# A change to a kernel

A Trainium2 kernel in raw Bass. Each change is traced through the code before it is run; then its result is given, and at the end why.

## The inputs

From the reference program:

~~~python
D_MODEL = 1024
BATCH = 1
SEQ = 2048
DEPTH = 1
D_MIX = D_MODEL
ATTN_WIDTH = D_MIX // 2
SSM_WIDTH = D_MIX - ATTN_WIDTH
QK_NOPE_DIM = 128
QK_ROPE_DIM = 64
V_HEAD_DIM = 128
N_ATTN_HEADS = ATTN_WIDTH // V_HEAD_DIM
Q_RANK = D_MODEL // 4
KV_RANK = D_MODEL // 8
ROPE_THETA = 10000.0
Q_BLOCK = 128
SSM_GROUP_CH = 16
SSM_GROUPS = SSM_WIDTH // SSM_GROUP_CH
SSM_STATE = 64
DT_MIN = 1e-3
DT_MAX = 1e-1
EPS = 1e-6
SPLITS = (Q_RANK, KV_RANK, QK_ROPE_DIM, ATTN_WIDTH, SSM_WIDTH, SSM_WIDTH)
D_IN = sum(SPLITS)
CTX_LEN = 256
GRID_W = 64
HEAD_DIM = 64
ATTN_HEADS = 8
ATTN_KV_HEADS = 2
GQA_GROUP = ATTN_HEADS // ATTN_KV_HEADS
RET_HEADS = 4
RET_QK_DIM = 64
RET_V_DIM = 128
ATTN_WIDTH_2 = ATTN_HEADS * HEAD_DIM
RET_WIDTH = RET_HEADS * RET_V_DIM
MIX_WIDTH = ATTN_WIDTH_2 + RET_WIDTH
PROJ_SIZES = (ATTN_WIDTH_2, ATTN_KV_HEADS * HEAD_DIM, ATTN_KV_HEADS * HEAD_DIM,
              RET_HEADS * RET_QK_DIM, RET_HEADS * RET_QK_DIM, RET_WIDTH, RET_WIDTH)
N_GROUPS = 4
def setup_inputs(seed=0):
    out = dict(first_inputs(seed))
    for name, value in second_inputs(seed + 1).items():
        if name != "x":
            out[name + "_2"] = value
    return out
def setup_inputs(seed=0):
    import zlib
    import numpy as np
    out = dict(_drawn_inputs(seed))
    spreads = {}
    factors = {'s5_lam_re': 64.0,
     'b_glu': 8.0,
     'ctx_2': 4.735,
     'c_ctx_2': 4.066,
     'b_ada_2': 6.044,
     'norm1_g_2': 5.173,
     'attn_q_norm_2': 8.0,
     'attn_k_norm_2': 8.0,
     'ret_gn_g_2': 8.0,
     'ret_gn_b_2': 8.0,
     'norm2_g_2': 4.031,
     'moe_b_grp_2': 8.0,
     'moe_b_exp_2': 27.973}
    for name, (base, spread) in spreads.items():
        noise = np.random.default_rng([zlib.crc32(name.encode()), seed]).standard_normal(out[name].shape)
        drawn = base * np.exp(spread * noise) if base else spread * noise
        out[name] = jnp.asarray(drawn.astype(out[name].dtype))
    for name, factor in factors.items():
        out[name] = (out[name] * factor).astype(out[name].dtype)
    return out
~~~

## The kernel

This version passes the check below. Parts that the changes do not touch are left out, as marked.

~~~python
import math
from contextlib import ExitStack
import numpy as np
import concourse.bass as bass
from concourse import mybir
F32 = mybir.dt.float32
I32 = mybir.dt.int32
U32 = mybir.dt.uint32
F32R = mybir.dt.float32r
ALU = mybir.AluOpType
ACT = mybir.ActivationFunctionType
AX_X = mybir.AxisListType.X
ds = bass.ds
P = 128
BANK = 512
DM = 1024
KC = DM // P
SEQ = 2048
NT = SEQ // P
EPS = 1e-6
QR, KVR, RD = 256, 128, 64
# ... lines 22 to 24 left out
SM = SW // P
# ... lines 26 to 28 left out
NCH = SEQ // T8
NG, GC, NS = 32, 16, 64
# ... lines 31 to 35 left out
def bcast(ap, shape):
    return ap.to_broadcast(shape)
class Tile:
    def __init__(self, i, b, n):
        self.i, self.b, self.n, self.first = i, b, n, isinstance(i, int) and i == 0
    def before(self):
        return Tile(self.i - 1, 1 - self.b, self.n if self.b else self.n - 1)
    def tokens(self):
        return ds(self.i * P, P)
def tile_at(i):
    return Tile(i, i % 2, i // 2)
def tiles(eng, n, body, last=1):
    body(tile_at(0))
    turns = (n - 1 - last) // 2
    assert 1 + 2 * turns + last == n
    with eng.Fori(0, turns) as j:
        body(Tile(2 * j + 1, 1, j))
        body(Tile(2 * j + 2, 0, j + 1))
    for i in range(n - last, n):
        body(tile_at(i))
# ... lines 56 to 81 left out
    def sb(self, name, shape, dt=F32):
        return self.ctx.enter_context(self.nc.sbuf_tensor(f"{self.stage}_{name}", shape, dt))
    def ps(self, name, shape=(P, BANK), dt=F32):
# ... lines 85 to 88 left out
def in_turn(eng, sem):
    n = [0]
    def do(ins):
        n[0] += 1
        ins.then_inc(sem, 1)
        eng.wait_ge(sem, n[0])
    return do
# ... lines 96 to 113 left out
        loaded, step, reduced, done = (k.sem(n) for n in ("pos_loaded", "rope_step", "rope_reduced", "rope_done"))
# ... lines 115 to 134 left out
def project_1(nc, I, D, C, cos1, sin1):
    with ExitStack() as ctx:
# ... lines 137 to 142 left out
        square = k.sb("square", [P, DM])
# ... lines 144 to 157 left out
        ssq, std, rstd = ([k.sb(f"{n}{b}", [P, 1]) for b in range(2)] for n in ("ssq", "std", "rstd"))
# ... lines 159 to 165 left out
        S = {n: k.sem(n) for n in names}
# ... lines 167 to 170 left out
            def wait(sem, value):
                sp.wait_ge(sem, value)
                sp.sem_inc(S["sp_turn"], 1)
# ... lines 174 to 201 left out
            def tile(t):
                if not (isinstance(t.i, int) and t.i >= NT - 2):
                    wait(S["hT_ps"], 2 * t.i + 2)
                    load_x(t.i + 2, t.b)
                store_first(t)
                if not t.first:
                    store_second(t.before())
# ... lines 209 to 344 left out
        def _(dve):
# ... lines 346 to 348 left out
            def rotate(i, src, dst, heads, done):
                shape = [P, heads, half]
                cos = bcast(cos1[:, ds(i, 1), :], shape)
                sin = bcast(sin1[:, ds(i, 1), :], shape)
# ... lines 353 to 418 left out
def attention(nc, C, stage, heads, dv, key_tiles, scale, nope, key_sets, sets_of_head, value_parts, parts_of_head, load_query,
              query_dmas, values, out):
    with ExitStack() as ctx:
# ... lines 422 to 426 left out
        KT = k.sb("KT", [P, nk])
# ... lines 428 to 436 left out
        OB = [k.sb(f"OB{b}", [P, heads * dv]) for b in range(2)]
        top, bias, total, inverse = ([k.sb(f"{n}{b}", [P, 1]) for b in range(2)] for n in ("top", "bias", "total", "inverse"))
# ... lines 439 to 446 left out
        S = {n: k.sem(n) for n in names}
# ... lines 448 to 450 left out
        stored = [k.sem(f"stored{b}") for b in range(2)]
# ... lines 452 to 454 left out
        def before(t, h):
            return (t, h - 1) if h else (t.before(), heads - 1)
# ... lines 457 to 459 left out
        def _(sp):
            wait = waiting_sp(sp, S["sp_turn"])
# ... lines 462 to 476 left out
            def tile(t):
                if not (isinstance(t.i, int) and t.i >= NT - 2):
                    wait(S["q_split"], t.i + 2)
                    load_query(sp, RQ, ds((t.i + 2) * P, P), S["q_loaded"])
                if not t.first:
                    store(t.before())
            def store(t):
                wait(S["o_ready"], (t.i + 1) * heads)
                sp.dma_start(out[t.tokens(), :], OB[t.b][:]).then_inc(stored[t.b], 16)
# ... lines 486 to 508 left out
            def tile(t):
                low_queries(Tile(t.i + 1, 1 - t.b, t.n + t.b))
# ... lines 511 to 568 left out
            def tile(t):
                for h in range(heads):
                    for g in range(banks):
                        scores(t, h, g)
                        if not (t.first and h == 0):
                            of_unit_before(between[g], t, h)
# ... lines 575 to 578 left out
        def _(act):
# ... lines 580 to 585 left out
            def exps(t, h, b):
# ... lines 587 to 590 left out
                for g, m in groups:
                    act.activation(PR[b][:, g * BANK:g * BANK + m * P], pS[:, g, 0:m * P], ACT.Exp, bias=bias[b][:], scale=scale,
                                   accum_out=sums[b][:, g:g + 1]).then_inc(S["p_ready"], 1)
            def tile(t):
                for h in range(heads):
                    if not (t.first and h == 0):
                        move(*before(t, h))
                    exps(t, h, h % 2)
# ... lines 599 to 601 left out
        def _(dve):
# ... lines 603 to 606 left out
            def top_of(t, h, b):
# ... lines 608 to 611 left out
                dve.tensor_scalar(bias[b][:], top[b][:], -scale, None, ALU.mult).then_inc(S["bias_ready"], 1)
# ... lines 613 to 617 left out
            def finish(t, h, b):
                u = unit(t, h)
                dve.wait_ge(S["p_ready"], (u + 1) * banks)
                dve.tensor_reduce(total[b][:], sums[b][:], AX_X, ALU.add).then_inc(S["total_ready"], 1)
                dve.wait_ge(S["total_ready"], u + 1)
                dve.reciprocal(inverse[b][:], total[b][:]).then_inc(S["inverse_ready"], 1)
                dve.wait_ge(S["inverse_ready"], u + 1)
                dve.wait_ge(S["o_ps"], u + 1)
                if h == 0:
                    dve.wait_ge(stored[t.b], 16 * t.n + 16)
                dve.tensor_scalar(OB[t.b][:, h * dv:(h + 1) * dv], pO[:, 0:dv], inverse[b][:], None, ALU.mult).then_inc(S["o_ready"], 1)
# ... lines 629 to 666 left out
            finish(tile_at(NT - 1), heads - 1, 1)
# ... lines 668 to 679 left out
GB = 8
DG = 2 * GB
def s5(nc, I, D, C):
    with ExitStack() as ctx:
        k = Kit(nc, ctx, "s5")
        small = {n: k.sb(n, [P, DG]) for n in """lam_re lam_im log_dt dt mag_arg ang mag mag8 kk sin cos lr lr1 li t1 t2 den fr fi
            sin8 cos8 m1 m2""".split()}
        coef_a, coef_b = k.sb("coef_a", [P, 2 * DG]), k.sb("coef_b", [P, 2 * DG])
        raw = {n: k.sb(n, [P, DG, GC]) for n in ("b_v", "b_u", "c_v", "c_u")}
        d_col = k.sb("d_col", [P, GB])
        X = k.sb("X", [P, GB, NCH])
        TV, TU = (k.sb(n, [P, 2 * DG, T8 + 1, GC]) for n in ("TV", "TU"))
        column = {"Bb": 0, "Cf": GB, "Bf": 2 * GB, "Cb": 3 * GB}
        q1, q2, q3, q4 = (k.sb(f"q{n}", [P, 2 * DG, GC]) for n in range(4))
        WB = k.sb("WB", [P, 2 * DG, P])
        KS = k.sb("KS", [GC, DG, P])
        LF, LB, LL = (k.sb(n, [P, GB, P]) for n in ("LF", "LB", "LL"))
        COS, SIN = k.sb("COS", [P, DG, NCH]), k.sb("SIN", [P, DG, NCH])
        R1, R2 = k.sb("R1", [P, DG, NCH]), k.sb("R2", [P, DG, NCH])
        Y = k.sb("Y", [P, GB, NCH])
        pW = [k.ps(f"pW{b}") for b in range(2)]
# ... lines 701 to 707 stand in the diff
            @block.gpsimd
            def _(pool):
                pool.memset(LF[:], 0.0)
                pool.memset(LB[:], 0.0).then_inc(zeroed, 1)
# ... lines 712 to 717 stand in the diff
                def _(sp):
                    for n in ("lam_re", "lam_im", "log_dt"):
                        sp.dma_start(small[n][:], I[n][:, q, :]).then_inc(S["loaded"], 16)
                    for n in raw:
                        sp.dma_start(raw[n][:], I[n][:, q, :, :]).then_inc(S["loaded"], 16)
                    sp.dma_start(d_col[:], I["d_col"][:, q, :]).then_inc(S["loaded"], 16)
                    for t in range(T8):
                        sp.dma_start(X[t * GC:(t + 1) * GC, :, :], u_view[t, :, ds(q * GB, GB), :]).then_inc(S["x_loaded"], 16)
                    sp.wait_ge(S["loaded"], 128)
                    sp.wait_ge(S["k_moved"], 4)
                    for t in range(T8):
                        rows = slice(t * GC, (t + 1) * GC)
                        sp.dma_start(LF[rows, :, t * GC:P], KS[:, 0:GB, 0:P - t * GC]).then_inc(S["L_dma"], 16)
                        sp.dma_start(LB[rows, :, 0:(t + 1) * GC], KS[:, GB:DG, P - (t + 1) * GC:P]).then_inc(S["L_dma"], 16)
                    sp.wait_ge(S["L_dma"], 256)
                    sp.wait_ge(S["x_loaded"], 128)
                    sp.wait_ge(S["y_moved"], 4)
                    for t in range(T8):
                        sp.dma_start(y_view[t, :, ds(q * GB, GB), :], Y[t * GC:(t + 1) * GC, :, :]).then_inc(S["y_stored"], 16)
                    sp.wait_ge(S["y_stored"], 128)
                @block.vector
                def _(dve):
                    m = {n: small[n][:] for n in small}
                    do = in_turn(dve, S["step"])
                    def tt(out, a, b, op):
                        return do(dve.tensor_tensor(out, a, b, op))
# ... lines 744 to 748 left out
                    reduce_angle(dve, do, m["sin"], m["kk"], m["ang"], False)
                    reduce_angle(dve, do, m["cos"], m["kk"], m["ang"], True)
                    dve.sem_inc(S["reduced"], 1)
                    do(dve.tensor_scalar(raw["b_u"][:], raw["b_u"][:], C["half_sign"][:], None, ALU.mult))
                    F, B = slice(0, GB), slice(GB, DG)
                    def power_0(table, what):
                        at = column[what]
# ... lines 756 to 759 left out
                    dve.wait_ge(S["sines_ready"], 1)
# ... lines 761 to 773 left out
                    tt(m["fi"], m["t1"], m["t2"], ALU.subtract)
                    tt(m["fi"], m["fi"], m["den"], ALU.mult)
                    shape = [P, DG, GC]
                    fr, fi = (bcast(m[n].unsqueeze(2), shape) for n in ("fr", "fi"))
                    a, b = q1[:, 0:DG, :], q2[:, 0:DG, :]
                    tt(a, raw["b_v"][:], fr, ALU.mult)
                    tt(b, raw["b_u"][:], fi, ALU.mult)
                    for what, d in (("Bf", F), ("Bb", B)):
                        tt(power_0(TV, what), a[:, d], b[:, d], ALU.subtract)
# ... lines 783 to 786 left out
                    for what, d, sign in (("Bb", B, 1.0), ("Cf", F, -1.0), ("Bf", F, 1.0), ("Cb", B, -1.0)):
                        at = slice(column[what], column[what] + GB)
                        do(dve.tensor_copy(coef_a[:, at], m["lr"][:, d]))
                        do(dve.tensor_scalar(coef_b[:, at], m["li"][:, d], sign, None, ALU.mult))
                    shape = [P, DG, GC]
                    for n in range(T8):
                        halves = ((slice(0, DG), n, n + 1), (slice(DG, 2 * DG), T8 - n, T8 - n - 1))
                        for cols, old, new in halves:
                            ca, cb = (bcast(x[:, cols].unsqueeze(2), shape) for x in (coef_a, coef_b))
                            dve.tensor_tensor(q1[:, cols], TV[:, cols, old], ca, ALU.mult)
                            dve.tensor_tensor(q2[:, cols], TU[:, cols, old], cb, ALU.mult)
                            dve.tensor_tensor(q3[:, cols], TU[:, cols, old], ca, ALU.mult)
                            last = dve.tensor_tensor(q4[:, cols], TV[:, cols, old], cb, ALU.mult)
                        do(last)
                        for cols, old, new in halves:
                            dve.tensor_tensor(TV[:, cols, new], q1[:, cols], q2[:, cols], ALU.subtract)
# ... lines 803 to 840 stand in the diff
                        dve.tensor_tensor(R2[:, j, :], pX[j % 4][:, NCH:2 * NCH], SIN[:, j, :], ALU.mult).then_inc(S["turned"], 1)
                    dve.wait_ge(S["turned"], DG)
                    tt(R1[:], R1[:], R2[:], ALU.add)
                    for j in range(DG):
                        d = dve.tensor_tensor_scan(R2[:, j, :], bcast(m["mag8"][:, j:j + 1], [P, NCH]), R1[:, j, :], 0.0, ALU.mult, ALU.add)
# ... lines 846 to 853 stand in the diff
                def _(act):
                    act.wait_ge(S["loaded"], 128)
                    act.activation(small["dt"][:], small["log_dt"][:], ACT.Exp).then_inc(S["dt_ready"], 1)
                    act.wait_ge(S["angle_ready"], 1)
                    act.activation(small["mag"][:], small["mag_arg"][:], ACT.Exp)
                    act.activation(small["mag8"][:], small["mag_arg"][:], ACT.Exp, scale=float(T8))
                    act.wait_ge(S["reduced"], 1)
                    act.activation(small["sin"][:], small["sin"][:], ACT.Sin)
                    act.activation(small["cos"][:], small["cos"][:], ACT.Sin).then_inc(S["sines_ready"], 1)
# ... lines 863 to 868 left out
                    for j in range(GB // 2):
                        act.wait_ge(S["y_ps"], j + 1)
                        act.activation(Y[:, 2 * j:2 * j + 2, :].rearrange("p a b -> p (a b)"), pY[j % 2][:], ACT.Copy).then_inc(S["y_moved"], 1)
                @block.tensor
                def _(pe):
# ... lines 874 to 876 left out
                    for j in range(8):
                        if j >= 2:
                            pe.wait_ge(S["w_moved"], j - 1)
                        for jj in range(4):
                            dg = (4 * j + jj) % DG
                            w = eight((TV, TU)[j // 4], "Bf" if dg < GB else "Bb", dg % GB, dg < GB)
                            w = pe.transpose(pW[j % 2][:, jj * P:(jj + 1) * P], w, C["ident"][:])
# ... lines 884 to 898 left out
                    for j in range(DG):
# ... lines 900 to 903 left out
                        pe.matmul(pX[j % 4][:, NCH:2 * NCH], WB[:, DG + j, :], x, start=True, stop=True).then_inc(S["s_ps"], 1)
                    pe.wait_ge(S["L_ready"], 1)
                    pe.wait_ge(S["products_1"], 1)
                    pe.wait_ge(S["products_2"], 1)
                    for g in range(GB):
                        if g % 2 == 0 and g >= 4:
                            pe.wait_ge(S["y_moved"], g // 2 - 1)
# ... lines 911 to 916 left out
                        if g % 2:
                            mm.then_inc(S["y_ps"], 1)
# ... lines 919 to 923 left out
def waiting_sp(sp, turn):
    def wait(sem, value):
        sp.wait_ge(sem, value)
        sp.sem_inc(turn, 1)
    return wait
def mix_1(nc, I, D, C):
    with ExitStack() as ctx:
# ... lines 931 to 944 left out
        yt, yh, y2, th, v, th2, a, sq, thg, tha, junk = (k.sb(n, [P, SM, P]) for n in "yt yh y2 th v th2 a sq thg tha junk".split())
# ... lines 946 to 955 left out
        S = {n: k.sem(n) for n in names}
        loaded, x_loaded, stored = ([k.sem(f"{n}{b}") for b in range(2)] for n in ("loaded", "x_loaded", "stored"))
# ... lines 958 to 960 left out
        def _(sp):
            wait = waiting_sp(sp, S["turn"])
            for b in range(2):
                sp.sem_inc(stored[b], 16)
            def load(t):
                tok, b = t.tokens(), t.b
                sp.dma_start(AO[b][:], D["ao"][tok, :]).then_inc(loaded[b], 16)
                sp.dma_start(GA[b][:], D["ga"][tok, :]).then_inc(loaded[b], 16)
                sp.dma_start(GS[b][:], D["gs"].rearrange("(m p) t -> p m t", p=P)[:, :, tok]).then_inc(loaded[b], 16)
            def load_x(t):
                sp.dma_start(XT[t.b][:], I["x"][t.tokens(), :]).then_inc(x_loaded[t.b], 16)
# ... lines 972 to 980 left out
            def store(t):
                wait(S["x1_ready"], t.i + 1)
                sp.dma_start(D["x1"][t.tokens(), :], X1[t.b][:]).then_inc(stored[t.b], 16)
            def tile(t):
                if not t.first:
                    store(t.before())
                    if not (isinstance(t.i, int) and t.i == NT - 1):
                        nxt = Tile(t.i + 1, 1 - t.b, t.n + t.b)
                        load_x(nxt)
                if not (isinstance(t.i, int) and t.i >= NT - 2):
                    wait(S["cs_ready"], t.i + 1)
                    wait(S["av_ready"], t.i + 1)
                    load(Tile(t.i + 2, t.b, t.n + 1))
# ... lines 994 to 1039 left out
                dve.scalar_tensor_tensor(flat(tha), flat(tha), 1.0, GA[b][:], ALU.add, ALU.mult).then_inc(S["step"], 1)
# ... lines 1041 to 1050 left out
                dve.tensor_tensor(a[:], a[:], thg[:], ALU.mult).then_inc(S["step"], 1)
# ... lines 1052 to 1160 left out
def modulations(nc, I, D, C, M):
    with ExitStack() as ctx:
# ... lines 1163 to 1166 left out
        R = [k.sb(f"R{b}", [P, BANK]) for b in range(2)]
# ... lines 1168 to 1172 left out
        S = {n: k.sem(n) for n in names}
# ... lines 1174 to 1184 left out
        def _(sp):
            wait = waiting_sp(sp, S["turn"])
# ... lines 1187 to 1237 left out
        def _(dve):
# ... lines 1239 to 1247 left out
            def part(p, gate, before):
                for b in range(2):
                    if gate is None:
                        dve.wait_ge(S["cols_ps"], 2 * before + b + 1)
                        bias = bcast(b_col[:, ds(p * KC + 4 * b, 4)].unsqueeze(2), [P, 4, 2])
# ... lines 1253 to 1261 left out
            for n, at in ((0, KC), (1, 4 * KC)):
                scale = mod[:, at:at + KC, :]
# ... lines 1264 to 1267 left out
HA, HKV, HD = 8, 2, 64
# ... lines 1269 to 1275 left out
def project_2(nc, I, D, C, M):
    with ExitStack() as ctx:
# ... lines 1278 to 1280 left out
        cos, sin = k.sb("cos", [P, NT, HD // 2]), k.sb("sin", [P, NT, HD // 2])
        X = [k.sb(f"X{b}", [P, DM]) for b in range(2)]
        HT = [k.sb(f"HT{b}", [P, KC, P]) for b in range(2)]
        junk = k.sb("junk", [P, DM])
# ... lines 1285 to 1295 left out
        ssq, std, rstd = ([k.sb(f"{n}{b}", [P, 1]) for b in range(2)] for n in ("ssq", "std", "rstd"))
# ... lines 1297 to 1301 left out
        S = {n: k.sem(n) for n in names}
        x_loaded, stored = ([k.sem(f"{n}{b}") for b in range(2)] for n in ("x_loaded", "stored"))
# ... lines 1304 to 1313 left out
        def _(sp):
            wait = waiting_sp(sp, S["turn"])
# ... lines 1316 to 1325 left out
            def store(t):
                tok, b, one = t.tokens(), t.b, S["turn"]
                wait(S["g_moved"], t.i + 1)
                wait(S["v_moved"], t.i + 1)
                wait(S["zk_moved"], t.i + 1)
                sp.dma_start(D["va"][tok, :], VA[b][:]).then_inc(stored[b], 16)
                sp.dma_start(D["vr"][tok, :], VR[b][:]).then_inc(stored[b], 16)
                sp.dma_start(D["gr"][tok, :], GR[b][:]).then_inc(stored[b], 16)
                wait(S["kr_moved"], t.i + 1)
                sp.dma_start(D["krt"][tok, :], KR[b][:]).then_inc(stored[b], 16)
                wait(S["tr_moved"], 3 * t.i + 4)
                sp.dma_start(D["qka"].rearrange("(c p) t -> p c t", p=P)[:, :, tok], TA[b][:]).then_inc(stored[b], 16)
                qk = D["qkr"].rearrange("(c p) t -> p c t", p=P)
                sp.dma_start(qk[:, 0:2, tok], TR[b][:, 0:2, :]).then_inc(stored[b], 16)
                sp.dma_start(qk[:, 2:4, tok], TR[b][:, 2:4, :]).then_inc(stored[b], 16)
            def tile(t):
                if not (isinstance(t.i, int) and t.i >= NTT - 2):
                    wait(S["hT_ps"], 2 * t.i + 2)
                    load_x(t.i + 2, t.b, isinstance(t.i, int) and t.i + 2 >= NT)
                if not t.first:
                    store(t.before())
# ... lines 1347 to 1493 left out
def retention(nc, I, D, C):
    with ExitStack() as ctx:
# ... lines 1496 to 1504 left out
        KT = k.sb("KT", [P, NT + NC2, H2])
        KZ = k.sb("KZ", [P, NT + NC2, 2 * H2])
# ... lines 1507 to 1511 left out
        O = k.sb("O", [P, NT, RV])
# ... lines 1513 to 1519 left out
        S = {n: k.sem(n) for n in names}
# ... lines 1521 to 1530 left out
        with nc.Fori(0, HR) as h:
            with nc.Block() as block:
# ... lines 1533 to 1567 left out
                def _(dve):
# ... lines 1569 to 1612 left out
                    for n in range(NT):
                        last = dve.bn_aggr(aggr[:, n, :], stats[:, n, :])
# ... lines 1615 to 1617 left out
                    for n in range(NT):
                        last = dve.tensor_scalar(O[:, n, :], O[:, n, :], aggr[:, n, 0:1], rs[:, n:n + 1], ALU.subtract, ALU.mult)
# ... lines 1620 to 1622 left out
                    dve.scalar_tensor_tensor(O[:], O[:], 0.5, TG[:], ALU.mult, ALU.mult).then_inc(S["out_ready"], 1)
# ... lines 1624 to 1660 left out
NE = NGRP * EPG
# ... lines 1662 to 1665 left out
def mix_2(nc, I, D, C, M):
    with ExitStack() as ctx:
# ... lines 1668 to 1673 left out
        X2 = [k.sb(f"X2{b}", [P, DM]) for b in range(2)]
        XH = [k.sb(f"XH{b}", [P, DM]) for b in range(2)]
        HT = k.sb("HT", [P, KC, P])
        junk = k.sb("junk", [P, DM])
        ssq, std, rstd = (k.sb(n, [P, 1]) for n in ("ssq", "std", "rstd"))
# ... lines 1679 to 1682 left out
        S = {n: k.sem(n) for n in names}
        loaded, x_loaded, stored = ([k.sem(f"{n}{b}") for b in range(2)] for n in ("loaded", "x_loaded", "stored"))
        block = ctx.enter_context(nc.Block())
        @block.sync
        def _(sp):
            wait = waiting_sp(sp, S["turn"])
            for b in range(2):
                sp.sem_inc(stored[b], 32)
            def load(t):
                tok, b = t.tokens(), t.b
                sp.dma_start(CAT[b][:, 0:QA], D["ao2"][tok, :]).then_inc(loaded[b], 16)
                sp.dma_start(CAT[b][:, QA:DM], D["ret"][tok, :]).then_inc(loaded[b], 16)
# ... lines 1695 to 1703 left out
            def store(t):
                wait(S["xh_ready"], t.i + 1)
                sp.dma_start(D["x2"][t.tokens(), :], X2[t.b][:]).then_inc(stored[t.b], 16)
                sp.dma_start(D["h"][t.tokens(), :], XH[t.b][:]).then_inc(stored[t.b], 16)
            def tile(t):
                if not (isinstance(t.i, int) and t.i >= NT - 2):
                    wait(S["ct_ps"], 2 * t.i + 2)
                    load(Tile(t.i + 2, t.b, t.n + 1))
                if not t.first:
                    store(t.before())
                    if not (isinstance(t.i, int) and t.i == NT - 1):
                        load_x(Tile(t.i + 1, 1 - t.b, t.n + t.b))
# ... lines 1716 to 1760 left out
        def _(act):
            def modulate(t):
                if not t.first:
                    act.wait_ge(S["l_ps"], t.i)
                for half in range(2):
                    act.wait_ge(S["h_ps"], 2 * t.i + half + 1)
                    for c in range(4 * half, 4 * half + 4):
                        a = act.activation(HT[:, c, :], pH[half][:, (c % 4) * P:(c % 4 + 1) * P], ACT.Identity,
                                           bias=M["mod"][:, 3 * KC + c, 0:1], scale=M["mod"][:, 4 * KC + c, 0:1])
                    a.then_inc(S["h_ready"], 1)
            def tile(t):
                i, b = t.i, t.b
                for half in range(2):
                    act.wait_ge(S["ct_ps"], 2 * i + half + 1)
                    act.activation(CT[b][:, 4 * half:4 * half + 4, :].rearrange("p a b -> p (a b)"), pT[half][:], ACT.Copy).then_inc(S["ct_ready"], 1)
                if not t.first:
                    modulate(t.before())
                act.wait_ge(S["x2_ready"], i + 1)
                act.activation(junk[:], X2[b][:], ACT.Square, accum_out=ssq[:]).then_inc(S["ssq_done"], 1)
                act.wait_ge(S["ssq_done"], i + 1)
                act.activation(std[:], ssq[:], ACT.Sqrt, bias=C["eps"][:], scale=1 / DM).then_inc(S["std_ready"], 1)
# ... lines 1782 to 1786 left out
            def tile(t):
                i, b = t.i, t.b
                dve.wait_ge(S["m_ps"], i + 1)
                dve.wait_ge(stored[b], 32 * t.n + 32)
                dve.tensor_tensor(X2[b][:], pM[:].rearrange("p a b -> p (a b)"), gate[:], ALU.mult).then_inc(S["gated"], 1)
                dve.wait_ge(S["gated"], i + 1)
                dve.wait_ge(x_loaded[b], 16 * t.n + 16)
                dve.tensor_tensor(X2[b][:], X2[b][:], X1[b][:], ALU.add).then_inc(S["x2_ready"], 1)
                if not t.first:
                    logits(t.before())
                dve.wait_ge(S["std_ready"], i + 1)
                dve.reciprocal(rstd[:], std[:]).then_inc(S["rstd_ready"], 1)
                dve.wait_ge(S["rstd_ready"], i + 1)
                dve.tensor_scalar(XH[b][:], X2[b][:], rstd[:], None, ALU.mult).then_inc(S["xh_ready"], 1)
# ... lines 1801 to 1805 left out
def dispatch(nc, I, D, C, M):
    with ExitStack() as ctx:
# ... lines 1808 to 1815 left out
        within, before, place = (k.sb(n, [P, NT, NE]) for n in ("within", "before", "place"))
        rev4, rev8 = k.sb("rev4", [P, NGRP]), k.sb("rev8", [P, EPG])
        mult, blocks_c = k.sb("mult", [P, NE, NT]), k.sb("blocks_c", [P, NB])
        cnt, nblk, last, start = (k.sb(n, [P, NE]) for n in "cnt nblk last start".split())
# ... lines 1820 to 1828 left out
        S = {n: k.sem(n) for n in names}
# ... lines 1830 to 1850 left out
        def _(dve):
# ... lines 1852 to 1855 left out
            def first_of(out, values, top, rev, scratch, n):
                shape = [P, NT, n]
# ... lines 1858 to 1874 left out
            do(dve.tensor_reduce(s1["m1"][:], sel[:], AX_X, ALU.max))
            first_of(oh1[:], sel[:], s1["m1"][:], rev8, tmp8[:], EPG)
            do(dve.scalar_tensor_tensor(sel2[:], oh1[:], -BIG, sel[:], ALU.mult, ALU.add))
            do(dve.tensor_reduce(s1["m2"][:], sel2[:], AX_X, ALU.max))
# ... lines 1879 to 1922 left out
def experts(nc, I, D, C, M):
    with ExitStack() as ctx:
# ... lines 1925 to 1938 left out
        S = {n: k.sem(n) for n in names}
        g_loaded, u_loaded, d_loaded, i_loaded, x_loaded, stored = ([k.sem(f"{n}{b}") for b in range(2)] for n in
                                                                     ("g_loaded", "u_loaded", "d_loaded", "i_loaded", "x_loaded", "stored"))
# ... lines 1942 to 1947 left out
        def _(sp):
            wait = waiting_sp(sp, S["turn"])
            for b in range(2):
                sp.sem_inc(stored[b], 16)
            def load(t, waits):
                b = t.b
                e = sp.value_load(M["block_expert"][0:1, ds(t.i, 1)], min_val=0, max_val=NE - 1)
                if waits:
                    wait(S["t_ps"], 2 * t.i - 2)
                sp.dma_start(IDX[b][:], D["slots"][ds(t.i * P, P), :]).then_inc(i_loaded[b], 16)
                for W, w, sem, used in ((WG, wg, g_loaded, "g_ps"), (WU, wu, u_loaded, "u_ps"), (WD, wd, d_loaded, "d_ps")):
                    if waits:
                        wait(S[used], t.i - 1)
                    sp.dma_start(W[b][:], w[:, ds(e, 1), :, :].rearrange("p e k n -> p (e k) n")).then_inc(sem[b], 16)
            def store(t):
                wait(S["y_ready"], t.i + 1)
                sp.dma_start(D["yb"][ds(t.i * P, P), :], Y[t.b][:]).then_inc(stored[t.b], 16)
            load(tile_at(0), False)
            load(tile_at(1), False)
            def tile(t):
                if not (isinstance(t.i, int) and t.i >= NB - 2):
                    load(Tile(t.i + 2, t.b, t.n + 1), True)
                store(t)
            def skipped(t):
                wait(S["t_ps"], 2 * t.i + 2)
                sp.sem_inc(i_loaded[t.b], 16)
                for sem, used in ((g_loaded, "g_ps"), (u_loaded, "u_ps"), (d_loaded, "d_ps")):
                    wait(S[used], t.i + 1)
                    sp.sem_inc(sem[t.b], 16)
# ... lines 1977 to 1981 left out
        def _(pool):
            def tile(t):
                pool.wait_ge(i_loaded[t.b], 16 * t.n + 16)
                pool.sem_inc(S["pool_turn"], 1)
                pool.indirect_dma_start(out=XG[t.b][:], out_offset=None, in_=D["h"],
                                        in_offset=bass.IndirectOffsetOnAxis(ap=IDX[t.b][:, 0:1], axis=0)).then_inc(x_loaded[t.b], 16)
            tiles(pool, NB, tile, last=3)
        @block.tensor
        def _(pe):
# ... lines 1991 to 2015 left out
            def tile(t):
                i = t.i
                pe.wait_ge(S["t_ready"], 2 * i + 2)
                if not t.first:
                    pe.wait_ge(S["silu_ready"], i)
                wide(t, pG, WG, g_loaded, "g_ps")
                if not t.first:
                    down(t.before())
                if not (isinstance(i, int) and i == NB - 1):
                    transposed(Tile(i + 1, 1 - t.b, t.n + t.b))
                wide(t, pU, WU, u_loaded, "u_ps")
            def skipped(t):
# ... lines 2028 to 2031 left out
                pe.sem_inc(S["g_ps"], 1)
                pe.wait_ge(S["hh_ready"], i)
                pe.wait_ge(d_loaded[1 - t.b], 16 * t.before().n + 16)
                pe.sem_inc(S["d_ps"], 1)
                pe.wait_ge(x_loaded[nxt.b], 16 * nxt.n + 16)
                pe.sem_inc(S["t_ps"], 2)
                pe.wait_ge(u_loaded[t.b], 16 * t.n + 16)
                pe.sem_inc(S["u_ps"], 1)
# ... lines 2040 to 2042 left out
        def _(act):
            def move(t):
                for half in range(2):
                    act.wait_ge(S["t_ps"], 2 * t.i + half + 1)
                    for c in range(4 * half, 4 * half + 4):
                        a = act.activation(XT[t.b][:, c, :], pT[half][:, (c % 4) * P:(c % 4 + 1) * P], ACT.Identity,
                                           bias=M["mod"][:, 3 * KC + c, 0:1], scale=M["mod"][:, 4 * KC + c, 0:1])
# ... lines 2050 to 2055 left out
            def tile(t):
                i = t.i
                act.wait_ge(S["g_ps"], i + 1)
                if not t.first:
                    act.wait_ge(S["silu_ready"], i)
                act.activation(TH[:], pG[:], ACT.Tanh, scale=0.5).then_inc(S["th_ready"], 1)
                if not t.first:
                    results(t.before())
                if not (isinstance(i, int) and i == NB - 1):
                    move(Tile(i + 1, 1 - t.b, t.n + t.b))
            def skipped(t):
# ... lines 2067 to 2069 left out
                act.sem_inc(S["th_ready"], 1)
                act.wait_ge(stored[before.b], 16 * before.n + 16)
                act.wait_ge(S["d_ps"], t.i)
                act.sem_inc(S["y_ready"], 1)
                act.wait_ge(S["t_ps"], 2 * t.i + 4)
                act.sem_inc(S["t_ready"], 2)
# ... lines 2076 to 2078 left out
        def _(dve):
            def tile(t):
                i, h = t.i, HH[t.b][:].rearrange("p a b -> p (a b)")
                dve.wait_ge(S["th_ready"], i + 1)
                dve.scalar_tensor_tensor(h, TH[:], 1.0, pG[:], ALU.add, ALU.mult).then_inc(S["silu_ready"], 1)
                dve.wait_ge(S["silu_ready"], i + 1)
                dve.wait_ge(S["u_ps"], i + 1)
                dve.scalar_tensor_tensor(h, h, 0.5, pU[:], ALU.mult, ALU.mult).then_inc(S["hh_ready"], 1)
            def skipped(t):
                dve.wait_ge(S["th_ready"], t.i + 1)
                dve.sem_inc(S["silu_ready"], 1)
                dve.wait_ge(S["u_ps"], t.i + 1)
                dve.sem_inc(S["hh_ready"], 1)
            tiles_in_use(dve, NB, in_use, tile, skipped)
def combine(nc, I, D, C, M, out):
    with ExitStack() as ctx:
        k = Kit(nc, ctx, "c")
        gate, final_g = k.sb("gate", [P, DM]), k.sb("final_g", [P, DM])
        IDX = [k.sb(f"IDX{b}", [P, 2], I32) for b in range(2)]
        WT = [k.sb(f"WT{b}", [P, 2]) for b in range(2)]
        Y1 = [k.sb(f"Y1{b}", [P, DM]) for b in range(2)]
# ... lines 2100 to 2106 stand in the diff
        block = ctx.enter_context(nc.Block())
        @block.sync
        def _(sp):
            wait = waiting_sp(sp, S["turn"])
            def load(t):
                sp.dma_start(X2[t.b][:], D["x2"][t.tokens(), :]).then_inc(x_loaded[t.b], 16)
            sp.dma_start(gate[:], D["gates"][:, DM:2 * DM]).then_inc(S["loaded_c"], 16)
            sp.dma_start(final_g[:], I["final_g"]).then_inc(S["loaded_c"], 16)
            load(tile_at(0))
# ... lines 2116 to 2135 stand in the diff
                                            in_offset=bass.IndirectOffsetOnAxis(ap=IDX[t.b][:, n:n + 1], axis=0)).then_inc(g_loaded[t.b], 16)
            tiles(pool, NT, tile)
        @block.scalar
        def _(act):
            act.wait_ge(S["loaded_c"], 32)
            def tile(t):
# ... lines 2142 to 2158 stand in the diff
                if not (isinstance(i, int) and i == NT - 1):
                    indices(Tile(i + 1, 1 - b, t.n + b))
                dve.wait_ge(S["y1_ready"], i + 1)
                dve.scalar_tensor_tensor(Y1[b][:], Y2[b][:], WT[b][:, 1:2], Y1[b][:], ALU.mult, ALU.add).then_inc(S["sum_ready"], 1)
                dve.wait_ge(S["sum_ready"], i + 1)
# ... lines 2164 to 2175 stand in the diff
        ("qn", H1 * DN, SEQ), ("kn", H1 * DN, SEQ), ("qr", H1 * RD, SEQ), ("kr", P, SEQ), ("v", SEQ, AW), ("ga", SEQ, AW),
        ("gs", SW, SEQ), ("u", SW, SEQ), ("y", SW, SEQ), ("ao", SEQ, AW), ("x1", SEQ, DM), ("gates", P, 2 * DM),
        ("va", SEQ + CTX, KA), ("vr", SEQ + CTX, RW), ("gr", SEQ + CTX, RW), ("krt", SEQ + CTX, RQ),
        ("qka", QA + KA, SEQ + CTX), ("qkr", 2 * RQ, SEQ + CTX), ("ao2", SEQ, QA), ("ret", SEQ, RW), ("x2", SEQ, DM),
        ("h", SEQ, DM), ("yb", NB * P, DM),
    ):
        D[name] = nc.dram_tensor("between_" + name, [rows, cols], F32, kind="Internal").ap()
    D["slots"] = nc.dram_tensor("between_slots", [NB * P, 1], I32, kind="Internal").ap()
    with ExitStack() as ctx:
        k = Kit(nc, ctx, "all")
        C = {"ident": k.sb("ident", [P, P]), "ones": k.sb("ones", [P, P]), "eps": k.sb("eps", [P, 1]),
             "one": k.sb("one", [P, 1]), "half_sign": k.sb("half_sign", [P, 1])}
        M = {"mod": k.sb("mod", [P, NMOD * KC, 2])}
        loaded = k.sem("loaded")
        with nc.Block() as block:
            @block.sync
            def _(sp):
                sp.dma_start(C["ident"][:], I["ident"]).then_inc(loaded, 16)
# ... lines 2194 to 2196 left out
            def _(dve):
                dve.memset(C["ones"][:], 1.0)
                dve.memset(C["eps"][:], EPS)
# ... lines 2200 to 2292 left out
~~~

## The check

Each version is built for the chip and then run in the instruction-level simulator with its race detector on. The run must end, and the outputs must be finite and agree with the reference within bounds. A version can fail by a data race, a semaphore race, a deadlock, NaN or inf, wrong values, a read of memory that it has not written, or a refusal by the build. The simulator fills memory that was never written with NaN and refuses most reads of bytes that still belong to an earlier tile.

## Change 1, to the kernel above

~~~diff
--- before.py
+++ after.py
@@ -701,7 +701,7 @@
         pX = [k.ps(f"pX{b}") for b in range(4)]
         pY = [k.ps(f"pY{b}") for b in range(2)]
         names = """loaded x_loaded dt_ready angle_ready reduced sines_ready powers_ready w_ps w_moved k_moved L_dma L_ready s_ps turned
-            scanned products_1 products_2 y_ps y_moved y_stored step pool_step""".split()
+            scanned products_1 products_2 y_ps y_moved y_stored step pool_step tables_ready""".split()
         S = {n: k.sem(n) for n in names}
         zeroed = k.sem("zeroed")
         with nc.Block() as block:
@@ -712,6 +712,17 @@
                 pool.wait_ge(zeroed, 1)
         u_view = D["u"].rearrange("(g c) (t n) -> t c g n", c=GC, t=T8)
         y_view = D["y"].rearrange("(g c) (t n) -> t c g n", c=GC, t=T8)
+        def double(tt, n):
+            shape = [P, DG, n]
+            c, s = (bcast(small[x][:].unsqueeze(2), shape) for x in ("cos8", "sin8"))
+            cos, sin = COS[:, :, 0:n], SIN[:, :, 0:n]
+            a, b, a2, b2 = (R[:, :, at:at + n] for R in (R1, R2) for at in (0, n))
+            tt(a, cos, c, ALU.mult)
+            tt(b, sin, s, ALU.mult)
+            tt(a2, sin, c, ALU.mult)
+            tt(b2, cos, s, ALU.mult)
+            tt(COS[:, :, n:2 * n], a, b, ALU.subtract)
+            tt(SIN[:, :, n:2 * n], a2, b2, ALU.add)
         with nc.Fori(0, NG // GB) as q:
             with nc.Block() as block:
                 @block.sync
@@ -803,38 +814,8 @@
                             last = dve.tensor_tensor(TU[:, cols, new], q3[:, cols], q4[:, cols], ALU.add)
                         do(last)
                     dve.sem_inc(S["powers_ready"], 1)
-                    c8, s8, m1, m2 = m["cos8"], m["sin8"], m["m1"], m["m2"]
-                    def square(c, s):
-                        tt(m1, c, c, ALU.mult)
-                        tt(m2, s, s, ALU.mult)
-                        do(dve.scalar_tensor_tensor(s8, c, 2.0, s, ALU.mult, ALU.mult))
-                        tt(c8, m1, m2, ALU.subtract)
-                    square(m["cos"], m["sin"])
-                    square(c8, s8)
-                    square(c8, s8)
-                    do(dve.memset(COS[:, :, 0:1], 1.0))
-                    do(dve.memset(SIN[:, :, 0:1], 0.0))
-                    n = 1
-                    while n < NCH:
-                        shape = [P, DG, n]
-                        c, s = bcast(c8.unsqueeze(2), shape), bcast(s8.unsqueeze(2), shape)
-                        cos, sin = COS[:, :, 0:n], SIN[:, :, 0:n]
-                        a, b = R1[:, :, 0:n], R1[:, :, n:2 * n]
-                        a2, b2 = R2[:, :, 0:n], R2[:, :, n:2 * n]
-                        dve.tensor_tensor(a, cos, c, ALU.mult)
-                        dve.tensor_tensor(b, sin, s, ALU.mult)
-                        dve.tensor_tensor(a2, sin, c, ALU.mult)
-                        tt(b2, cos, s, ALU.mult)
-                        dve.tensor_tensor(COS[:, :, n:2 * n], a, b, ALU.subtract)
-                        tt(SIN[:, :, n:2 * n], a2, b2, ALU.add)
-                        n *= 2
-                        if n < NCH:
-                            square(c8, s8)
-                    dve.wait_ge(S["L_dma"], 256)
-                    tt(LL[:], LF[:], LB[:], ALU.add)
-                    for g in range(GB):
-                        d = dve.scalar_tensor_tensor(LL[:, g, :], C["ident"][:], d_col[:, g:g + 1], LL[:, g, :], ALU.mult, ALU.add)
-                    d.then_inc(S["L_ready"], 1)
+                    dve.wait_ge(S["tables_ready"], 1)
+                    double(tt, NCH // 2)
                     for j in range(DG):
                         dve.wait_ge(S["s_ps"], j + 1)
                         dve.tensor_tensor(R1[:, j, :], pX[j % 4][:, 0:NCH], COS[:, j, :], ALU.mult)
@@ -846,8 +827,35 @@
                     d.then_inc(S["scanned"], 1)
                     dve.wait_ge(S["scanned"], 1)
                     dve.tensor_tensor(R1[:], R2[:], COS[:], ALU.mult).then_inc(S["products_1"], 1)
+                    dve.wait_ge(S["L_dma"], 256)
+                    tt(LL[:], LF[:], LB[:], ALU.add)
+                    for g in range(GB):
+                        d = dve.scalar_tensor_tensor(LL[:, g, :], C["ident"][:], d_col[:, g:g + 1], LL[:, g, :], ALU.mult, ALU.add)
+                    d.then_inc(S["L_ready"], 1)
                 @block.gpsimd
                 def _(pool):
+                    do = in_turn(pool, S["pool_step"])
+                    c8, s8, m1, m2 = (small[n][:] for n in ("cos8", "sin8", "m1", "m2"))
+                    def tt(out, a, b, op):
+                        do(pool.tensor_tensor(out, a, b, op))
+                    def square(c, s):
+                        tt(m1, c, c, ALU.mult)
+                        tt(m2, s, s, ALU.mult)
+                        tt(s8, c, s, ALU.mult)
+                        tt(s8, s8, s8, ALU.add)
+                        tt(c8, m1, m2, ALU.subtract)
+                    pool.wait_ge(S["sines_ready"], 1)
+                    square(small["cos"][:], small["sin"][:])
+                    square(c8, s8)
+                    square(c8, s8)
+                    do(pool.memset(COS[:, :, 0:1], 1.0))
+                    do(pool.memset(SIN[:, :, 0:1], 0.0))
+                    n = 1
+                    while n < NCH // 2:
+                        double(tt, n)
+                        n *= 2
+                        square(c8, s8)
+                    pool.sem_inc(S["tables_ready"], 1)
                     pool.wait_ge(S["scanned"], 1)
                     pool.tensor_tensor(SIN[:], R2[:], SIN[:], ALU.mult).then_inc(S["products_2"], 1)
                 @block.scalar
@@ -2100,7 +2108,8 @@
         Y2 = [k.sb(f"Y2{b}", [P, DM]) for b in range(2)]
         X2 = [k.sb(f"X2{b}", [P, DM]) for b in range(2)]
         junk = k.sb("junk", [P, DM])
-        ssq, std, rstd = (k.sb(n, [P, 1]) for n in ("ssq", "std", "rstd"))
+        OB = [k.sb(f"OB{b}", [P, DM]) for b in range(2)]
+        ssq, std, rstd = ([k.sb(f"{n}{b}", [P, 1]) for b in range(2)] for n in ("ssq", "std", "rstd"))
         names = "loaded_c turn idx_ready pool_turn y1_ready sum_ready step x3_ready ssq_done std_ready rstd_ready out_ready".split()
         S = {n: k.sem(n) for n in names}
         g_loaded, x_loaded, stored = ([k.sem(f"{n}{b}") for b in range(2)] for n in ("g_loaded", "x_loaded", "stored"))
@@ -2116,20 +2125,24 @@
             load(tile_at(1))
             for b in range(2):
                 sp.sem_inc(stored[b], 16)
-            def tile(t):
-                if not (isinstance(t.i, int) and t.i >= NT - 2):
-                    wait(S["x3_ready"], t.i + 1)
-                    load(Tile(t.i + 2, t.b, t.n + 1))
+            def store(t):
                 wait(S["out_ready"], t.i + 1)
-                sp.dma_start(out[t.tokens(), :], Y1[t.b][:]).then_inc(stored[t.b], 16)
-            tiles(sp, NT, tile, last=3)
+                sp.dma_start(out[t.tokens(), :], OB[t.b][:]).then_inc(stored[t.b], 16)
+            def tile(t):
+                if not t.first:
+                    store(t.before())
+                    if not (isinstance(t.i, int) and t.i == NT - 1):
+                        load(Tile(t.i + 1, 1 - t.b, t.n + t.b))
+            tiles(sp, NT, tile)
+            store(tile_at(NT - 1))
             for b in range(2):
                 sp.wait_ge(stored[b], 16 + 16 * (NT // 2))
         @block.gpsimd
         def _(pool):
             def tile(t):
                 pool.wait_ge(S["idx_ready"], t.i + 1)
-                pool.wait_ge(stored[t.b], 16 * t.n + 16)
+                if not t.first:
+                    pool.wait_ge(S["x3_ready"], t.i)
                 pool.sem_inc(S["pool_turn"], 1)
                 for n, y in ((0, Y1), (1, Y2)):
                     pool.indirect_dma_start(out=y[t.b][:], out_offset=None, in_=D["yb"],
@@ -2142,17 +2155,22 @@
                 i, b = t.i, t.b
                 act.wait_ge(g_loaded[b], 32 * t.n + 32)
                 act.activation(Y1[b][:], Y1[b][:], ACT.Copy, scale=WT[b][:, 0:1]).then_inc(S["y1_ready"], 1)
-                act.wait_ge(S["x3_ready"], i + 1)
-                act.activation(junk[:], Y2[b][:], ACT.Square, accum_out=ssq[:]).then_inc(S["ssq_done"], 1)
-                act.wait_ge(S["ssq_done"], i + 1)
-                act.activation(std[:], ssq[:], ACT.Sqrt, bias=C["eps"][:], scale=1 / DM).then_inc(S["std_ready"], 1)
+                if not t.first:
+                    norm(t.before())
+            def norm(t):
+                act.wait_ge(S["x3_ready"], t.i + 2)
+                act.activation(junk[:], X2[t.b][:], ACT.Square, accum_out=ssq[t.b][:]).then_inc(S["ssq_done"], 1)
+                act.wait_ge(S["ssq_done"], t.i + 1)
+                act.activation(std[t.b][:], ssq[t.b][:], ACT.Sqrt, bias=C["eps"][:], scale=1 / DM).then_inc(S["std_ready"], 1)
             tiles(act, NT, tile)
+            norm(tile_at(NT - 1))
         @block.vector
         def _(dve):
             def indices(t):
                 dve.tensor_scalar(IDX[t.b][:].unsqueeze(2), M["dest"][:, :, ds(t.i, 1)], 1.0, None, ALU.mult)
                 dve.tensor_scalar(WT[t.b][:].unsqueeze(2), M["weights"][:, :, ds(t.i, 1)], 1.0, None, ALU.mult).then_inc(S["idx_ready"], 1)
             dve.wait_ge(S["loaded_c"], 32)
+            dve.sem_inc(S["x3_ready"], 1)
             indices(tile_at(0))
             def tile(t):
                 i, b = t.i, t.b
@@ -2164,12 +2182,18 @@
                 dve.tensor_tensor(Y1[b][:], Y1[b][:], gate[:], ALU.mult).then_inc(S["step"], 1)
                 dve.wait_ge(S["step"], i + 1)
                 dve.wait_ge(x_loaded[b], 16 * t.n + 16)
-                dve.tensor_tensor(Y2[b][:], Y1[b][:], X2[b][:], ALU.add).then_inc(S["x3_ready"], 1)
+                dve.tensor_tensor(X2[b][:], Y1[b][:], X2[b][:], ALU.add).then_inc(S["x3_ready"], 1)
+                if not t.first:
+                    finish(t.before())
+            def finish(t):
+                i, b = t.i, t.b
                 dve.wait_ge(S["std_ready"], i + 1)
-                dve.reciprocal(rstd[:], std[:]).then_inc(S["rstd_ready"], 1)
+                dve.reciprocal(rstd[b][:], std[b][:]).then_inc(S["rstd_ready"], 1)
                 dve.wait_ge(S["rstd_ready"], i + 1)
-                dve.scalar_tensor_tensor(Y1[b][:], Y2[b][:], rstd[:], final_g[:], ALU.mult, ALU.mult).then_inc(S["out_ready"], 1)
+                dve.wait_ge(stored[b], 16 * t.n + 16)
+                dve.scalar_tensor_tensor(OB[b][:], X2[b][:], rstd[b][:], final_g[:], ALU.mult, ALU.mult).then_inc(S["out_ready"], 1)
             tiles(dve, NT, tile)
+            finish(tile_at(NT - 1))
 def block_pair_kernel(nc, I, out):
     D = {}
     for name, rows, cols in (
~~~

### Trace

1. Hunks in order.
 - s5 names: adds `tables_ready`.
 - New `double(tt, n)`: reads `cos8`, `sin8`, writes scratch in R1/R2 and columns n to 2n of COS/SIN.
 - DVE: the table building goes, leaving `wait_ge(S["tables_ready"], 1)` and `double(tt, NCH // 2)`; the LL block moves below `products_1`.
 - Pool: builds the tables with `pool_step`, m1, m2, cos8, sin8.
 - combine: adds OB (two buffers), and doubles ssq, std, rstd.
 - SP: stores OB one tile late and loads X2 after that store.
 - Pool gather: waits `x3_ready` instead of `stored`.
 - ACT: `norm` one tile late, reading X2.
 - DVE: `x3_ready` pre-incremented by 1, the sum goes to X2, `finish` runs one tile late.

2. Table arithmetic, NCH = 2048/8 = 256 (T8 = 8 follows from 8 row blocks of 16 in 128 partitions). Three squares raise the angle to 8 steps. The Pool loop takes n = 1, 2, ..., 64. At n = 1 it fills column 1, then squares. At n = 64 it fills 64 to 127, n becomes 128, and it squares once more. DVE's `double(tt, 128)` then fills 128 to 255 with the 128-column rotation. The old loop also squared at n = 128 and not at 256. The sine was `(c*2)*s`; it is now `c*s` added to itself, the same up to exact doubling. Does overwriting s8 before c8 spoil the square? m1 and m2 hold both squares first, and c8 is `m1 - m2`, so nothing is lost.

3. Scratch layout in `double`: the generator yields R1[0:n], R1[n:2n], R2[0:n], R2[n:2n], unpacked as a, b, a2, b2. The uses are cos·c, sin·s, sin·c, cos·s: difference to COS, sum to SIN. At n = 128 the slices reach 256, exactly the width.

4. Pool ordering. The Trainium skill's GPSIMD page warns that consecutive Pool instructions are no barrier between the Q7 cores. Here every operation, memsets included, goes through `do`, which increments `pool_step` and waits. The count per trip is 3·5 + 2 + 7·(6+5) = 94, from zero. The printed Pool block before the change used no `pool_step`. The operands are SBUF fp32 tensors, and `tensor_tensor` with SBUF operands is already issued on Pool.

5. Who writes Pool's inputs? `small["cos"]` and `small["sin"]` come from two ACT Sin activations, and the second increments `sines_ready`, on which Pool waits. ACT is strict FIFO by the skill. Can DVE overwrite cos or sin meanwhile? The old `square(m["cos"], m["sin"])` sat after the powers and needed the values intact; the partly unprinted lines before it compute coefficients from them. The printed writes go to fi, t1, t2, coef and q; m1 and m2 appear only in the removed square.

6. Handover to DVE. `pool.sem_inc(S["tables_ready"], 1)` follows a `do` that waited for the last square, so COS, SIN, c8, s8 and Pool's scratch accesses are finished. DVE touches R1, R2, COS, SIN in no earlier printed line of the trip. DVE's own `double` waits on each step, so the later `R1[:, j, :]` writes come after its scratch reads. Pool's later in-place SIN product waits `scanned`, after all DVE's SIN reads, which `turned` closed. How the semaphores are cleared per trip is left out; the new name is in the same S list as the others.

7. Moved LL block. Could PE wait for L_ready before something DVE needs first? PE does its transposes, KS work and all 16 pX groups before `pe.wait_ge(S["L_ready"], 1)`. DVE needs only `s_ps` for those. `L_dma` 256 depends on `loaded` and `k_moved`, neither waiting for LL. After products_1, DVE forms LL and raises L_ready; PE then has all three. No cycle. LF and LB are rewritten only in the next trip, after SP waited for y_stored, which needs L_ready.

8. combine counts. x3_ready starts at 1 through `dve.sem_inc`, and tile i's add makes it i+2. Norm(t) waits t+2, so tile t's add is complete. Pool's tile t waits t: at t = 1 the value 1 is met by the preset; at t = 2 it needs tile 0's add; at t = 15 tile 13's. Does that free Y1[b], Y2[b]? Their readers are ACT's scale (before y1_ready), the sum (sum_ready waited), the gate multiply (step waited), and the add itself. Since the result now goes to X2, nothing reads Y1 or Y2 afterwards. The previous gather on the same g_loaded was seen by ACT before that add, so its 32 counts do not mix.

9. X2 reuse. SP at t = 1 stores tile 0 after out_ready ≥ 1, then loads tile 2 into X2[0]. Tile 0's readers are norm(0) and finish(0); finish waits std_ready, behind ssq_done, so both reads precede out_ready. At t = 14 it loads tile 15, at t = 15 nothing. Tile(1).next is (2, 0, 1), and x_loaded[0] ≥ 32 matches its second load. `tiles` with last=1: 1 + 2·7 + 1 = 16.

10. Deadlock by hand. DVE tile 1 adds, then finish(0) needs std_ready 1. ACT in tile 1 scales Y1[1] first and then norm(0), with x3_ready ≥ 2 already met. out_ready 1 follows, SP loads tile 2, and DVE tile 2 gets x_loaded. Pool's tile 2 needs only tile 0's add. Middle t = 8: finish(7) needs norm(7) in ACT tile 8, whose y1_ready came before it. End: DVE tile 15 runs finish(14), ACT's trailing norm(15) needs 17 = 1 + 16, and trailing finish(15) raises out_ready to 16 for store(15).

11. Output and small buffers. finish waits stored[b] ≥ 16n + 16: 16 by preset at tile 0, 32 after tile 0's store at tile 2. At tile 15, 128 = 16 + 7·16. SP's last wait of 144 is 16 + 8·16. For ssq[b] and std[b], norm(t+2) waits for an add that DVE issues after finish(t), whose std_ready wait and waited reciprocal have closed both reads. junk's earlier write was closed by ssq_done. Does finish(t) read X2 right behind its own add? The std_ready wait passes through ACT's x3_ready wait, so the add is visible. rstd[b] of t+2 comes after x_loaded of t+2, which follows out_ready.

12. Indices: tile i writes IDX and WT of buffer 1-b. Tile i-1's gather finished before its y1_ready, and DVE's WT read before sum_ready. Finish reads neither. OB adds 8 KiB per partition to a stage of about a dozen 4 KiB buffers, far from the limit.

13. Weighing: no failing access was found. The riskiest new one is the gather into Y1/Y2 without waiting for a store; `pool.wait_ge(S["x3_ready"], t.i)` with the preset closes it. The remaining doubt lies in the unprinted per-trip clearing and in unprinted uses of the small tiles. The forecast is that the version passes.

Verdict before the run: it passes the check (chance of passing: 88 in 100).

### Result

The version passed the check.

## Why change 1 passed

A near version deadlocked:

~~~text
DeadlockException: Deadlock detected!
simulate(): machine quiescent with 9 timeline(s) still parked — deadlock:
  Core 0: SP waits for DVE, DVE waits for SP.
  The program has branches, so an instruction said to be still to come may never run.
  Core 0: SP is stuck at I-14312 (EventSemaphore, just before kernel.py:2128): c_out_ready (Sem252) is 0 and must be >= 1. DVE I-14510 (TensorScalarPtr, kernel.py:2192) would add 1, but comes 4 instructions after I-14503, where DVE is stuck; 3 more instructions would add to it.
[cut]
~~~

From that version to this one (the hunks that bear on the fault; 7 others are left out):

~~~diff
--- before.py
+++ after.py
@@ -2122,4 +2123,5 @@
             sp.dma_start(final_g[:], I["final_g"]).then_inc(S["loaded_c"], 16)
             load(tile_at(0))
+            load(tile_at(1))
             for b in range(2):
                 sp.sem_inc(stored[b], 16)
~~~

The place most easily broken is the X2 prefetch in `combine`. `finish(t.before())` now runs one tile late, after the next tile's add, so tile 1's add needs its X2 before `out_ready` can reach 1. On SP, trip 1 does `store(t.before())`, which waits for `out_ready` ≥ 1, and then loads tile 2; trip 0 loads nothing. Tile 1 can therefore come only from the second initial line, `load(tile_at(1))`.

The near version lacked that line. Its SP is stuck with `c_out_ready` at 0, needing 1, and the adding instruction lies 4 instructions beyond the point where DVE is stuck. DVE is said to wait for SP. The message is cut before naming DVE's semaphore; likely it is `x_loaded[1]`, in `dve.wait_ge(x_loaded[b], 16 * t.n + 16)`, because `std_ready` comes from ACT and `stored[0]` was preset to 16.

The rule comes from the code: two loads ahead of the loop, then one load behind each store, as long as a tile is left to load. The other differences (single `ssq`/`std`/`rstd`, earlier LL, Pool building the whole table) do not enter this cycle, and those alone were not run.

The trace in hindsight. The forecast was right. Steps 9 and 10 decided it with the store, load and finish order, but step 10 opened with "DVE tile 1 adds" without naming `load(tile_at(1))`, the line that makes this possible.

False: step 10, "Pool's tile 2 needs only tile 0's add". It also waits `idx_ready` ≥ 3, which DVE's tile 1 gives through `indices`; no cycle results. Also false: step 5, "The printed writes go to fi, t1, t2, coef and q". The printed lines only read t1 and t2, and they also write TV and TU; none of the printed writes after `sines_ready` goes to cos or sin. Step 4's "every operation" holds for the table building only: Pool's last SIN product is signalled by `products_2`, not through `do`.

The recounted 94 Pool steps, 17, 128 and 144 hold. Steps 2, 5, 6 and 7 leaned partly on left-out lines; the pass settles for the checker the per-trip semaphore clearing and the unseen uses of the small tiles, but nothing about the chip.

To carry over. When a consumer's finishing step is moved one tile late and the producer loads only after a store, count the loads issued before the loop: the tile processed before the first store must already be among them.
